# Seeding the PEER accumulators with the residual on TensorE, and reworking the final norm, its output staging and its store and reload bookkeeping

A Trainium2 kernel in raw Bass, reviewed for correctness before it was run.

## The reference

~~~python
import jax, jax.numpy as jnp
from jax import lax
import numpy as np
D_MODEL = 1024
BATCH = 1
SEQ = 1024
DEPTH = 1
D_MIX = D_MODEL
RET_HEADS = 4
RET_QK_DIM = 64
RET_V_DIM = 128
RET_QK = RET_HEADS * RET_QK_DIM
RET_WIDTH = RET_HEADS * RET_V_DIM
GDN_HEADS = 4
GDN_HEAD_DIM = 128
GDN_WIDTH = GDN_HEADS * GDN_HEAD_DIM
CONV_K = 4
CONV_CH = 3 * GDN_WIDTH
CHUNK = 128
ROPE_BASE = 10000.0
NORM_EPS = 1e-6
PEER_HEADS = 8
PEER_KEYS = 128
PEER_EXPERTS = PEER_KEYS * PEER_KEYS
PEER_QDIM = 256
PEER_HALF = PEER_QDIM // 2
PEER_TOPK = 16
PEER_BLOCK = 128
SPLITS = (RET_QK, RET_QK, RET_WIDTH, RET_WIDTH, GDN_WIDTH, GDN_WIDTH, GDN_WIDTH, GDN_WIDTH, GDN_HEADS, GDN_HEADS)
IN_COLS = sum(SPLITS)
kernel_name = 'hybrid_retention_gdn_peer'
def _rmsnorm(x, w):
    xf = x.astype(jnp.float32)
    y = xf * lax.rsqrt(jnp.mean(xf * xf, axis=-1, keepdims=True) + NORM_EPS)
    return (y * w.astype(jnp.float32)).astype(x.dtype)
def _heads(t, n_heads):
    b, t_len, _ = t.shape
    return t.reshape(b, t_len, n_heads, -1).transpose(0, 2, 1, 3)
def _rope(t):
    t_len, d = t.shape[-2], t.shape[-1]
    half = d // 2
    inv = ROPE_BASE ** (-jnp.arange(half, dtype=jnp.float32) / half)
    ang = jnp.arange(t_len, dtype=jnp.float32)[:, None] * inv[None, :]
    cos, sin = jnp.cos(ang), jnp.sin(ang)
    t1, t2 = t[..., :half], t[..., half:]
    return jnp.concatenate([t1 * cos - t2 * sin, t1 * sin + t2 * cos], axis=-1)
def _retention(q, k, v):
    b, h, t_len, dk = q.shape
    n = t_len // CHUNK
    lg = jnp.log1p(-jnp.exp2(-5.0 - jnp.arange(h, dtype=jnp.float32)))
    k = k * (dk ** -0.5)
    q = q.reshape(b, h, n, CHUNK, dk)
    k = k.reshape(b, h, n, CHUNK, dk)
    v = v.reshape(b, h, n, CHUNK, -1)
    idx = jnp.arange(CHUNK, dtype=jnp.float32)
    diff = idx[:, None] - idx[None, :]
    decay = jnp.where(diff >= 0, jnp.exp(lg[:, None, None] * jnp.maximum(diff, 0.0)), 0.0)
    scores = jnp.einsum('bhnid,bhnjd->bhnij', q, k) * decay[None, :, None]
    intra = jnp.einsum('bhnij,bhnje->bhnie', scores, v)
    k_dec = k * jnp.exp(lg[:, None] * (CHUNK - 1.0 - idx))[None, :, None, :, None]
    chunk_kv = jnp.einsum('bhncd,bhnce->nbhde', k_dec, v)
    chunk_decay = jnp.exp(lg * CHUNK)[None, :, None, None]
    def step(state, kv):
        return state * chunk_decay + kv, state
    _, s_prev = lax.scan(step, jnp.zeros_like(chunk_kv[0]), chunk_kv)
    q_dec = q * jnp.exp(lg[:, None] * (idx + 1.0))[None, :, None, :, None]
    inter = jnp.einsum('bhncd,nbhde->bhnce', q_dec, s_prev)
    return (intra + inter).reshape(b, h, t_len, -1)
def _gated_delta_rule(q, k, v, g, beta):
    b, h, t_len, dk = q.shape
    dv = v.shape[-1]
    n = t_len // CHUNK
    q = (q * (dk ** -0.5)).reshape(b, h, n, CHUNK, dk)
    k = k.reshape(b, h, n, CHUNK, dk)
    v = v.reshape(b, h, n, CHUNK, dv)
    g = g.reshape(b, h, n, CHUNK)
    beta = beta.reshape(b, h, n, CHUNK)
    gc = jnp.cumsum(g, axis=-1)
    causal = jnp.tril(jnp.ones((CHUNK, CHUNK), dtype=bool))
    strict = jnp.tril(jnp.ones((CHUNK, CHUNK), dtype=bool), -1)
    gdiff = gc[..., :, None] - gc[..., None, :]
    lmask = jnp.where(causal, jnp.exp(jnp.where(causal, gdiff, 0.0)), 0.0)
    kb = k * beta[..., None]
    kkt = jnp.einsum('bhnid,bhnjd->bhnij', kb, k) * lmask
    m = jnp.eye(CHUNK, dtype=kkt.dtype) + jnp.where(strict, kkt, 0.0)
    rhs = jnp.concatenate([v * beta[..., None], kb * jnp.exp(gc)[..., None]], axis=-1)
    sol = lax.linalg.triangular_solve(m, rhs, left_side=True, lower=True, unit_diagonal=True)
    u, w = sol[..., :dv], sol[..., dv:]
    attn = jnp.einsum('bhnid,bhnjd->bhnij', q, k) * lmask
    q_dec = q * jnp.exp(gc)[..., None]
    glast = gc[..., -1:]
    k_st = k * jnp.exp(glast - gc)[..., None]
    dec = jnp.exp(glast[..., 0])
    xs = tuple(jnp.moveaxis(t, 2, 0) for t in (q_dec, attn, u, w, k_st, dec))
    def step(state, inp):
        qd, at, uc, wc, ks, dc = inp
        v_new = uc - jnp.einsum('bhcd,bhde->bhce', wc, state)
        o = jnp.einsum('bhcd,bhde->bhce', qd, state) + jnp.einsum('bhij,bhje->bhie', at, v_new)
        state = state * dc[..., None, None] + jnp.einsum('bhcd,bhce->bhde', ks, v_new)
        return state, o
    s0 = jnp.zeros((b, h, dk, dv), dtype=q.dtype)
    _, o = lax.scan(step, s0, xs)
    return jnp.moveaxis(o, 0, 2).reshape(b, h, t_len, dv)
def _causal_short_conv(x, w):
    ch = x.shape[-1]
    return lax.conv_general_dilated(x, w[:, None, :], window_strides=(1,), padding=[(CONV_K - 1, 0)],
                                    dimension_numbers=('NWC', 'WIO', 'NWC'), feature_group_count=ch)
def _peer(h, wq, sub_keys, u_tab, v_tab):
    b, t_len, d = h.shape
    hb = h.reshape(-1, PEER_BLOCK, d)
    def block(xb):
        q = (xb @ wq).reshape(PEER_BLOCK, PEER_HEADS, 2, PEER_HALF)
        s = jnp.einsum('thpd,hpkd->thpk', q, sub_keys).astype(jnp.float32)
        s1, i1 = lax.top_k(s[:, :, 0], PEER_TOPK)
        s2, i2 = lax.top_k(s[:, :, 1], PEER_TOPK)
        cand = (s1[..., :, None] + s2[..., None, :]).reshape(PEER_BLOCK, PEER_HEADS, -1)
        cid = (i1[..., :, None] * PEER_KEYS + i2[..., None, :]).reshape(PEER_BLOCK, PEER_HEADS, -1)
        best, pos = lax.top_k(cand, PEER_TOPK)
        ids = jnp.take_along_axis(cid, pos, axis=-1).reshape(PEER_BLOCK, -1)
        gate = jax.nn.softmax(best, axis=-1).reshape(PEER_BLOCK, -1)
        act = jax.nn.gelu(jnp.einsum('tkd,td->tk', u_tab[ids], xb).astype(jnp.float32), approximate=False)
        return jnp.einsum('tk,tkd->td', (gate * act).astype(xb.dtype), v_tab[ids])
    return lax.map(block, hb).reshape(b, t_len, d)
def setup_inputs(seed: int = 0) -> dict:
    key = jax.random.key(seed)
    ks = jax.random.split(key, 16)
    f32 = jnp.float32
    def nrm(k, shape, scale):
        return jax.random.normal(k, shape, f32) * scale
    x = nrm(ks[0], (BATCH, SEQ, D_MODEL), 1.0)
    ln1_w = 1.0 + nrm(ks[1], (DEPTH, D_MODEL), 0.02)
    w_in = nrm(ks[2], (DEPTH, D_MODEL, IN_COLS), D_MODEL ** -0.5)
    ret_norm_w = 1.0 + nrm(ks[3], (DEPTH, RET_WIDTH), 0.02)
    conv_w = nrm(ks[4], (DEPTH, CONV_K, CONV_CH), CONV_K ** -0.5)
    A_log = jnp.log(jax.random.uniform(ks[5], (DEPTH, GDN_HEADS), f32, 1.0, 16.0))
    dt = jnp.exp(jax.random.uniform(ks[6], (DEPTH, GDN_HEADS), f32, np.log(1e-3), np.log(1e-1)))
    dt_bias = dt + jnp.log(-jnp.expm1(-dt))
    gdn_norm_w = 1.0 + nrm(ks[7], (DEPTH, GDN_HEAD_DIM), 0.02)
    w_out = nrm(ks[8], (DEPTH, D_MIX, D_MODEL), D_MIX ** -0.5)
    ln2_w = 1.0 + nrm(ks[9], (DEPTH, D_MODEL), 0.02)
    peer_wq = nrm(ks[10], (DEPTH, D_MODEL, PEER_HEADS * PEER_QDIM), D_MODEL ** -0.5)
    peer_keys = nrm(ks[11], (DEPTH, PEER_HEADS, 2, PEER_KEYS, PEER_HALF), PEER_HALF ** -0.5)
    peer_u = nrm(ks[12], (DEPTH, PEER_EXPERTS, D_MODEL), D_MODEL ** -0.5)
    peer_v = nrm(ks[13], (DEPTH, PEER_EXPERTS, D_MODEL), PEER_HEADS ** -0.5)
    lnf_w = 1.0 + nrm(ks[14], (D_MODEL,), 0.02)
    return {'x': x, 'ln1_w': ln1_w, 'w_in': w_in, 'ret_norm_w': ret_norm_w, 'conv_w': conv_w,
            'A_log': A_log, 'dt_bias': dt_bias, 'gdn_norm_w': gdn_norm_w, 'w_out': w_out,
            'ln2_w': ln2_w, 'peer_wq': peer_wq, 'peer_keys': peer_keys, 'peer_u': peer_u,
            'peer_v': peer_v, 'lnf_w': lnf_w}
def reference(x, ln1_w, w_in, ret_norm_w, conv_w, A_log, dt_bias, gdn_norm_w, w_out,
              ln2_w, peer_wq, peer_keys, peer_u, peer_v, lnf_w):
    f32 = jnp.float32
    offsets = [int(o) for o in np.cumsum(SPLITS)[:-1]]
    for l in range(DEPTH):
        h = _rmsnorm(x, ln1_w[l])
        proj = (h @ w_in[l]).astype(f32)
        rq, rk, rv, rg, gq, gk, gv, gz, ga, gb = jnp.split(proj, offsets, axis=-1)
        q_r = _rope(_heads(rq, RET_HEADS))
        k_r = _rope(_heads(rk, RET_HEADS))
        o_r = _retention(q_r, k_r, _heads(rv, RET_HEADS))
        mu = jnp.mean(o_r, axis=-1, keepdims=True)
        var = jnp.mean(jnp.square(o_r - mu), axis=-1, keepdims=True)
        o_r = ((o_r - mu) * lax.rsqrt(var + NORM_EPS)).transpose(0, 2, 1, 3).reshape(x.shape[0], x.shape[1], RET_WIDTH)
        y_r = o_r * ret_norm_w[l].astype(f32) * jax.nn.silu(rg)
        qkv = jax.nn.silu(_causal_short_conv(jnp.concatenate([gq, gk, gv], axis=-1), conv_w[l].astype(f32)))
        cq, ck, cv = jnp.split(qkv, 3, axis=-1)
        q_g = _heads(cq, GDN_HEADS)
        k_g = _heads(ck, GDN_HEADS)
        q_g = q_g * lax.rsqrt(jnp.sum(q_g * q_g, axis=-1, keepdims=True) + NORM_EPS)
        k_g = k_g * lax.rsqrt(jnp.sum(k_g * k_g, axis=-1, keepdims=True) + NORM_EPS)
        g_dec = -jnp.exp(A_log[l].astype(f32)) * jax.nn.softplus(ga + dt_bias[l].astype(f32))
        beta = jax.nn.sigmoid(gb)
        o_g = _gated_delta_rule(q_g, k_g, _heads(cv, GDN_HEADS),
                                g_dec.transpose(0, 2, 1), beta.transpose(0, 2, 1))
        o_g = _rmsnorm(o_g.transpose(0, 2, 1, 3), gdn_norm_w[l].astype(f32))
        y_g = o_g.reshape(x.shape[0], x.shape[1], GDN_WIDTH) * jax.nn.silu(gz)
        mixed = jnp.concatenate([y_r, y_g], axis=-1).astype(x.dtype)
        x = x + mixed @ w_out[l]
        h2 = _rmsnorm(x, ln2_w[l])
        x = x + _peer(h2, peer_wq[l], peer_keys[l], peer_u[l], peer_v[l])
    return _rmsnorm(x, lnf_w)
_drawn_inputs = setup_inputs
def setup_inputs(seed=0):
    import zlib
    import numpy as np
    out = dict(_drawn_inputs(seed))
    spreads = {}
    factors = {'ret_norm_w': 43.566, 'gdn_norm_w': 40.732, 'lnf_w': 23.71, 'ln2_w': 17.854}
    for name, (base, spread) in spreads.items():
        noise = np.random.default_rng([zlib.crc32(name.encode()), seed]).standard_normal(out[name].shape)
        drawn = base * np.exp(spread * noise) if base else spread * noise
        out[name] = __import__('jax').numpy.asarray(drawn.astype(out[name].dtype))
    for name, factor in factors.items():
        out[name] = (out[name] * factor).astype(out[name].dtype)
    return out
~~~

## The kernel before

This version passed the check below.

Parts that the change does not touch are left out, as marked.

~~~python
from contextlib import ExitStack
import concourse.bass as bass
import numpy as np
from concourse import mybir
ALU = mybir.AluOpType
ACT = mybir.ActivationFunctionType
AX = mybir.AxisListType.X
F32 = mybir.dt.float32
U32 = mybir.dt.uint32
P = 128
D = 1024
KT = D // P
SEQ = 1024
NCH = SEQ // P
H = 4
DV = 128
EPS = 1e-6
WB = 256
IN_BLOCKS, OUT_BLOCKS, Q_BLOCKS = 14, 4, 8
BLOCKS = IN_BLOCKS + OUT_BLOCKS + Q_BLOCKS
PH, TOPK, KEYS = 8, 16, 128
SLOTS = PH * TOPK
PAIRS = SLOTS // 2
STEPS = NCH * PAIRS
LAG = 1
FINISH = 3
RING = 10
DIAGS = 6
DOTS = 16
LEVELS = 7
LOWEST = -3.0e38
CANDS = 4 * TOPK + (TOPK - 4) * 4
TAB = 1 + 1 + 1 + LEVELS + H
BANKS = 6
KIND = ["start", "alone"] + ["first", "second"] * ((NCH - 2) // 2)
GROUPS = [[(0, 1), (1, 2), (2, 4), (4, PH)] if n == 0 else [(0, 2), (2, 4), (4, PH)]
          for n in range(NCH)]
EARLY = ["w0", "w1"] + [f"uv{i}" for i in (8, 9, 0, 1, 2, 3, 4, 5, 6, 7)]
BUFFER = [EARLY[k % len(EARLY)] for k in range(BLOCKS)]
IN_NAMES = ("gk", "gq", "gv", "rqk", "rv", "rg", "gz")
LATE_NAMES, LATE_EVENTS = IN_NAMES[3:], ("qk_in", "vr_in", "gR_in", "gG_in")
AHEAD = {"start": (0,), "alone": (0,), "first": (0, 1), "second": ()}
# ... lines 43 to 88 left out
KINDS = ("start", "alone", "first", "second")
USES = {kind: uses_of(kind) for kind in KINDS}
NUSES = {kind: len(USES[kind]) for kind in KINDS}
def started(per, n):
    return sum(per[KIND[m]] for m in range(n))
ALL_USES = [(n, *u) for n in range(NCH) for u in USES[KIND[n]]]
PLACE = {(n, u[0]): started(NUSES, n) + i for n in range(NCH) for i, u in enumerate(USES[KIND[n]])}
# ... lines 96 to 106 left out
LAST_FILL = last_fills()
# ... lines 108 to 112 left out
LAST_EARLY = {i: max((k for k, b in enumerate(BUFFER) if b == f"uv{i}"), default=None) for i in range(RING)}
FILL = {4: 4, 5: 2, 7: 8, 8: 2, **{mark: 4 for mark in range(9, 21)}, 21: 3, 22: 3, 23: 10}
FIRST_Q = IN_BLOCKS + OUT_BLOCKS
# ... lines 116 to 121 left out
PIECES = ([2, 2.3, 1.7, 1, 1.6, 1.2, 2, 1.5]
          + [1.2, 0.8, 0.7, 0.8, 1.3, 0.8, 1.2, 0.8, 0.7, 0.8, 0.5, 0.8] + [0.6, 0.8, 1.4, 0.6]
          + [1.15, 1.15, 1.15, 1.15] + [0.8, 0.8] + [1.15, 1.15, 1.15, 1.15])
WINDOW = {"first": (16, 14), "second": (12, 8), None: (12, 8)}
# ... lines 126 to 134 left out
class Stream:
    def __init__(self, peer_turn, parts=1, known=lambda step: True):
        self.peer_turn, self.parts, self.known, self.done = peer_turn, parts, known, 0
    def __call__(self, place):
# ... lines 139 to 158 left out
def build(nc, x, w, w_ab, keysT, uv_tab, cols, rows, head_rows, tables, rope, qdec, small, out):
    with ExitStack() as ctx:
        def sb(name, shape, dt=F32):
            return ctx.enter_context(nc.sbuf_tensor(name, [P, *shape], dt))
        def sem(name):
            return ctx.enter_context(nc.semaphore(name))
# ... lines 165 to 205 left out
        cmask = sb("decayT", [H, P])
        kst = rowbuf[:, 512:1024].rearrange("p (h t) -> p h t", t=P)
        vnew = area[:, 8:10, :].rearrange("p a (b t) -> p (a b) t", t=P)
        wT = area[:, 6:8, :].rearrange("p a (b t) -> p (a b) t", t=P)
# ... lines 210 to 230 left out
        iota_f = sb("iota_f", [TOPK])
        uv = [sb(f"uv{i}", [2, D]) for i in range(RING)]
        h2 = [sb(f"h2_{i}", [2, D]) for i in range(2)]
        ids = [sb(f"ids{i}", [2, PAIRS], U32) for i in range(2)]
        gate = [sb(f"gate{i}", [2, PAIRS]) for i in range(2)]
        dots = sb("dots", [DOTS])
        gelu = sb("gelu", [2, 2])
        gated = sb("gated", [2, 2, P // 2])
        diag = sb("diag", [DIAGS, P // 2])
        bank = [ctx.enter_context(nc.psum_tensor(f"bank{i}", [P, 512], F32)) for i in range(BANKS + 2)]
        queue = [(bank[i], None) for i in range(BANKS)]
        bank_of, sums = {}, [bank[BANKS:]]
        y_ps = sums[0]
        per_chunk = {
            "ss1": 1, "sqrt1": 1, "rstd1": 1, "x_norm": 1, "rot": 1, "ret_qd": 1, "ret_out_ready": 1, "sqrt_ret": 1,
            "ret_mixed": 1, "conv_done": 3, "silu_conv": 3, "sq": 1, "beta_k": 1, "sp_in": 1, "exp_ab": 1,
            "ln_ab": 1, "beta_g": 1, "diff": 1, "kk_sums": 1, "exp_diff": 1, "small_exp": 1, "kst_scale": 1, "qd": 1,
            "kbe": 1, "T_init": 1, "gdn_ss": 1, "sqrt_gdn": 1, "mixed": 1, "ss2": 1, "sqrt2": 1, "rstd2": 1,
            "gated": PAIRS, "gelu": PAIRS, "y_sum": 2, "yss": 1, "sqrt_y": 1, "y_out": 1,
        }
        for _, e, m, _, _ in USES["start"] + USES["alone"]:
            per_chunk[e] = m
        S = {e: sem(e) for e in per_chunk}
        gate_in, gate_exp, routed, weighed = sem("gate_in"), sem("gate_exp"), sem("routed"), sem("weighed")
        full = sem("bank_full")
        late_made = sem("late_made")
        ahead_loaded, x2_loaded = sem("ahead_loaded"), sem("x2_loaded")
        const_in, x_loaded, y_stored = sem("const_in"), sem("x_loaded"), sem("y_stored")
        start_up, other_half = sem("start_up"), sem("other_half")
        w_loaded = [sem(f"w_loaded{i}") for i in range(2)]
        w_free = sem("w_free")
        early_loaded = [sem(f"early_loaded{i}") for i in range(RING)]
        uv_loaded = [sem(f"uv_loaded{i}") for i in range(RING)]
        u_used, v_used, diag_made = sem("u_used"), sem("v_used"), sem("diag_made")
        mix_chain, peer_chain = sem("mix_chain"), sem("peer_chain")
        late_in, rope_loaded = sem("late_in"), sem("rope_loaded")
        N_FIRST, N_CONST, N_LATE = 2, 5, 4
        first_in = sem("first_in")
        def event(name, n, i=0):
            return S[name], n * per_chunk[name] + i + 1 - (name == "wT")
        def event_before(name, n):
            return S[name], n * per_chunk[name]
        def filled(eng, name, c):
            eng.wait_ge(full, PLACE[c.n, name] + 1)
            return bank_of[c.n, name]
        def follows(eng, name, n):
            if n > 0:
                eng.wait_ge(*event_before(name, n))
        def chosen(n, g):
            return sum(len(groups) for groups in GROUPS[0:n]) + g + 1
        def group_of(n, pair):
            return next((g for g, (a, _) in enumerate(GROUPS[n]) if a * TOPK // 2 == pair), None)
        def consumed(k):
            if k == FIRST_Q:
                return full, PLACE[0, "q0a"] + 1
            if k % 2 == 0:
                return w_free, k // 2 + 1 - (k > FIRST_Q)
            if LAST_FILL[k // 2] is None:
                return late_made, k // 2 - 2
            return full, LAST_FILL[k // 2] + 1
        def weight_home(k):
            i = int(BUFFER[k][-1])
            if BUFFER[k][0] == "w":
                return wbuf[i][:, :, :], w_loaded[i]
            return uv[i][:, :, :].rearrange("p z (k c) -> p (z k) c", c=WB), early_loaded[i]
        block = ctx.enter_context(nc.Block())
        @block.sync
        def _(sp):
            sp.dma_start(rowbuf[:, :], x[0]).then_inc(x_loaded, 16)
            sp.dma_start(ident, tables[:, 0, :]).then_inc(first_in, 16)
            sp.dma_start(lnT[:, :, :], cols[:, 0:2 * KT].rearrange("p (z k) -> p z k", z=2)).then_inc(first_in, 16)
            loads = [0]
            def weights(blocks):
                for b in blocks:
                    k = loads[0]
                    loads[0] += 1
                    if earlier(k) is not None:
                        sp.wait_ge(*consumed(earlier(k)))
                    into, loaded = weight_home(k)
                    sp.dma_start(into, w[b]).then_inc(loaded, 16)
            weights(range(2))
            for dst, src in ((w_ab_sb[:, :, :], w_ab), (headsb[:, :], head_rows.partition_broadcast(P)),
                             (conv_w[:, :, :], cols[:, 2 * KT:2 * KT + 48].rearrange("p (c j) -> p c j", j=4)),
                             (tab[:, 1:, :], tables[:, 1:, :]), (normw[:, :], cols[:, 2 * KT + 48:])):
                sp.dma_start(dst, src).then_inc(const_in, 16)
            for n in range(NCH):
                c = Chunk(n)
                if n >= 2:
                    sp.wait_ge(*event("rot", n - 2))
                sp.dma_start(ropes[:, n % 2, :, :], rope[n]).then_inc(rope_loaded, 16)
                if c.kind == "first":
                    sp.dma_start(x_ahead, x[n + 1]).then_inc(ahead_loaded, 16)
                if c.kind != "second":
                    weights(range(2 if n == 0 else 0, IN_BLOCKS))
                if n >= 2:
                    sp.wait_ge(y_stored, 16 * (n - 1))
                sp.dma_start(acc[n % 2][:, :], x[n]).then_inc(x2_loaded, 16)
                weights(range(IN_BLOCKS, BLOCKS))
                if n + 1 < NCH and KIND[n + 1] != "second":
                    sp.wait_ge(*event("ss2", n))
                    sp.dma_start(rowbuf[:, :], x[n + 1]).then_inc(x_loaded, 16)
        @block.gpsimd
        def _(pool):
            nc.gpsimd.iota(ids[0][:, 0, 0:TOPK], [[1, TOPK]], base=0, channel_multiplier=0).then_inc(start_up, 1)
            pool.wait_ge(start_up, 1)
            nc.gpsimd.tensor_copy(iota_f[:, :], ids[0][:, 0, 0:TOPK]).then_inc(start_up, 1)
            for step in range(STEPS):
                n, pair = divmod(step, PAIRS)
                if group_of(n, pair) is not None:
                    pool.wait_ge(routed, chosen(n, group_of(n, pair)))
                for j in range(2):
                    i = 2 * step + j
                    if i >= RING:
                        pool.wait_ge(v_used, (i - RING) // 2 + 1)
                    else:
                        pool.wait_ge(*consumed(LAST_EARLY[i]))
                    nc.gpsimd.indirect_dma_start(
                        out=uv[i % RING][:, :, :].rearrange("p z d -> p (z d)"), out_offset=None, in_=uv_tab,
                        in_offset=bass.IndirectOffsetOnAxis(ap=ids[n % 2][:, j, pair:pair + 1], axis=0)
                    ).then_inc(uv_loaded[i % RING], 16)
        @block.tensor
        def _(pe):
            pe.wait_ge(first_in, 16 * N_FIRST)
            mm, tr = nc.tensor.matmul, nc.tensor.transpose
            def peer_turn(step):
                s = step - LAG
                if s < 0:
                    return
                if s % PAIRS == 0 and s > 0:
                    sums.append([])
                    for _ in range(2):
                        free, freed = queue.pop(0)
                        pe.wait_ge(*event(*freed))
                        sums[-1].append(free)
                    queue.extend((sums[-2][j], ("y_sum", s // PAIRS - 1, j)) for j in range(2))
                if s == 0:
                    pe.wait_ge(*event("x2", 0, 1))
                pe.wait_ge(diag_made, s + 1)
                for z in range(2):
                    for j in range(2):
                        i = 2 * s + j
                        done = mm(sums[s // PAIRS][z][64 * j:64 * j + 64, :], diag[:, i % DIAGS, :],
                                  uv[i % RING][:, 1, 512 * z:512 * z + 512], start=(s % PAIRS == 0),
                                  stop=(s % PAIRS == PAIRS - 1), skip_group_check=True)
                done.then_inc(v_used, 1)
            upto = Stream(peer_turn)
            used, blk = [0], [0]
            def take(n, name):
                u = used[0]
                assert ALL_USES[u][:2] == (n, name), (ALL_USES[u], n, name)
                used[0] += 1
                free, freed = queue.pop(0)
                if freed is not None:
                    pe.wait_ge(*event(*freed))
                _, _, taken, _, i, ahead = ALL_USES[u]
                queue.append((free, (taken, n + ahead, i)))
                bank_of[n, name] = free
                return free
            def given(ins):
                ins.then_inc(full, 1)
            def transposes(n, name, src, count):
                b = take(n, name)
                for i in range(count):
                    last = tr(b[:, P * i:P * i + P], src(i), ident)
                given(last)
            def weight_block():
# ... lines 397 to 412 left out
            def rows_product(b, half_, wb, src):
                for k in range(KT):
                    last = mm(b[:, WB * half_:WB * half_ + WB], src[:, k, :], wb[:, k, :],
                              start=(k == 0), stop=(k == KT - 1))
                return last
            def cols_product(b, half_, wb, src):
                for i in range(2):
                    o = P * (2 * half_ + i)
                    for k in range(KT):
                        last = mm(b[:, o:o + P], wb[:, k, P * i:P * i + P], src[:, k, :],
                                  start=(k == 0), stop=(k == KT - 1))
                return last
# ... lines 425 to 518 left out
            def mix(c, dealt):
# ... lines 520 to 655 left out
                for j in range(2):
                    pe.wait_ge(*event("x2", n, j))
                    transposes(n, f"h2T{j}", lambda i: acc[n % 2][:, P * (4 * j + i):P * (4 * j + i) + P], 4)
                turn()
# ... lines 660 to 671 left out
            def replicate(n):
                for i in range(4):
                    b, t0 = take(n, f"rep{i}"), 64 * (i // 2)
                    for k in range(4):
                        for q in range(2):
                            last = mm(b[64 * q:64 * q + 64, P * k:P * k + P], actT[:, 4 * (i % 2) + k, t0:t0 + 64],
                                      ident, start=True, stop=True)
                    given(last)
            def nothing():
# ... lines 681 to 690 left out
            def route(n, at):
# ... lines 692 to 700 left out
                if n == 0:
                    inputs(Chunk(1), lambda f: at(0.15 + 0.85 * f))
                elif n + 1 < NCH and KIND[n + 1] != "second":
                    inputs(Chunk(n + 1), at)
            chunks(upto, route, mix)
            assert used[0] == len(ALL_USES) and blk[0] == 2 * len(LAST_FILL)
        @block.scalar
        def _(act):
            A = nc.scalar.activation
            def peer_turn(step):
                if step < STEPS:
                    n, pair = divmod(step, PAIRS)
                    if group_of(n, pair) is not None:
                        act.wait_ge(weighed, chosen(n, group_of(n, pair)))
                    for j in range(2):
                        made = A(gated[:, step % 2, j, :], stack, ACT.Copy, scale=gate[n % 2][:, j, pair:pair + 1])
                    made.then_inc(S["gated"], 1)
                    act.wait_ge(u_used, 2 * step + 2)
                    d0 = 2 * step % DOTS
                    A(gelu[:, step % 2, :], dots[:, d0:d0 + 2], ACT.Gelu).then_inc(S["gelu"], 1)
                    if 2 * step >= DIAGS:
                        act.wait_ge(v_used, step - DIAGS // 2 + 1)
                    act.wait_ge(S["gated"], step + 1)
                    act.wait_ge(S["gelu"], step + 1)
                    for j in range(2):
                        made = A(diag[:, (2 * step + j) % DIAGS, :], gated[:, step % 2, j, :], ACT.Copy,
                                 scale=gelu[:, step % 2, j:j + 1])
                    made.then_inc(diag_made, 1)
                if step % PAIRS == FINISH and step > FINISH:
                    finish(step // PAIRS - 1)
            def finish(n):
                act.wait_ge(*event("y_sum", n, 1))
                A(h2[n % 2][:, 0, :], acc[n % 2][:, :], ACT.Square, accum_out=st[:, 60:61]).then_inc(S["yss"], 1)
                act.wait_ge(*event("yss", n))
                A(st[:, 59:60], st[:, 60:61], ACT.Sqrt, bias=eps_col[:, 0:1], scale=1.0 / D).then_inc(S["sqrt_y"], 1)
                act.wait_ge(*event("y_out", n))
                act.dma_start(out[n], acc[n % 2][:, :]).then_inc(y_stored, 16)
            upto = Stream(peer_turn)
            def heads(ap):
                return ap[:, :].rearrange("p (h t) -> p h t", t=P)
            def put(name, use, dst, c, f=ACT.Copy, **kw):
                A(dst, heads(filled(act, use, c)), f, **kw).then_inc(S[name], 1)
            def columns(name, use, dst, scale, c):
                b = filled(act, use, c)
                for i in range(4):
                    last = A(dst(i), b[:, P * i:P * i + P], ACT.Copy, scale=scale(i))
                last.then_inc(S[name], 1)
            def inputs(c, at):
                n, ahead = c.n, c.ahead
                at(0.14)
                if n == 0:
                    act.wait_ge(start_up, 3)
                    A(st[:, 84:85], eps_col[:, 0:1], ACT.Sqrt)
                mine = slice(0, D // 2 if n == 0 else D)
                junk = actT[:, :, :].rearrange("p k t -> p (k t)")
                for a in ahead:
                    if a:
                        act.wait_ge(ahead_loaded, 16 * c.pair + 16)
                        act.wait_ge(*event("ss1", n))
                    else:
                        act.wait_ge(x_loaded, 16 * c.rows_loads)
                    A(junk, x_ahead if a else rowbuf[:, :], ACT.Square, accum_out=st[:, 61 * a:61 * a + 1]
                      ).then_inc(S["ss1"], 1)
                for a in ahead:
                    act.wait_ge(*event("ss1", n + a))
                    A(st[:, 61 * a + 1:61 * a + 2], st[:, 61 * a:61 * a + 1], ACT.Sqrt, bias=eps_col[:, 0:1], scale=1.0 / D
                      ).then_inc(S["sqrt1"], 1)
                at(0.20 if n < 2 else 0.24)
                for a in ahead:
                    rows_in = x_ahead if a else rowbuf[:, :]
                    act.wait_ge(*event("rstd1", n + a))
                    A(rows_in[:, mine], rows_in[:, mine], ACT.Copy, scale=st[:, 61 * a + 2:61 * a + 3]
                      ).then_inc(S["x_norm"], 1)
                if n == 0:
# ... lines 775 to 822 left out
            def softplus(c):
                act.wait_ge(*event("ab_in", c.n))
                act.wait_ge(*event("sp_in", c.n))
                A(st[:, 8:12], st[:, 4:8], ACT.Exp)
                A(st[:, 12:16], ab[c.set][:, 1, :], ACT.Exp, scale=-1.0).then_inc(S["exp_ab"], 1)
                act.wait_ge(*event("exp_ab", c.n))
                A(st[:, 16:20], st[:, 8:12], ACT.Ln, bias=1.0).then_inc(S["ln_ab"], 1)
            def mix(c, turn):
                n = c.n
# ... lines 832 to 834 left out
                def roots():
                    b = filled(act, "ss", c)
                    A(st[:, root][:, 0:H], b[:, 0:H], ACT.Sqrt, bias=eps_col[:, 1:2], scale=float(DV))
                    act.wait_ge(*event("kk_sums", n))
                    A(st[:, root][:, H:2 * H], st[:, 88:92], ACT.Sqrt, bias=eps_col[:, 0:1]).then_inc(S["norm_in"], 1)
                def decays():
                    act.wait_ge(*event("diff", n))
# ... lines 842 to 850 left out
                act.wait_ge(*event("silu_conv", n, 1))
                A(norms[:, 0:4, :], conv[:, 0:4, :], ACT.Square).then_inc(S["sq"], 1)
                turn()
                if n == 0:
# ... lines 855 to 870 left out
                for i in range(1, LEVELS):
# ... lines 872 to 876 left out
                    if i == 3 + later:
                        act.wait_ge(*event("ret_out_ready", n))
                        A(st[:, 28:32], mv[:, :, 1], ACT.Sqrt, bias=eps_col[:, 0:1]).then_inc(S["sqrt_ret"], 1)
                    turn()
                def mixed_in(j):
# ... lines 882 to 899 left out
                act.wait_ge(*event("gdn_ss", n))
                A(st[:, 32:36], st[:, 52:56], ACT.Sqrt, bias=eps_col[:, 0:1], scale=1.0 / DV).then_inc(S["sqrt_gdn"], 1)
                turn()
                for j in range(2):
# ... lines 904 to 913 left out
                turn()
                act.wait_ge(*event("x2", n, 1))
                A(rowbuf[:, :], acc[n % 2][:, :], ACT.Square, accum_out=st[:, 0:1]).then_inc(S["ss2"], 1)
                act.wait_ge(*event("ss2", n))
                A(st[:, 1:2], st[:, 0:1], ACT.Sqrt, bias=eps_col[:, 0:1], scale=1.0 / D).then_inc(S["sqrt2"], 1)
                if n == 0:
                    act.wait_ge(late_in, 16 * N_LATE)
# ... lines 921 to 934 left out
                put("qT", "q1", qT[:, 4:8, :], c)
            def two(c, name, use, dst, scale=1.0):
                A(dst, heads(filled(act, use, c))[:, 0:2, :], ACT.Copy, scale=scale).then_inc(S[name], 1)
            def put_scores(c, j):
                act.wait_ge(*event("rstd2", c.n))
                put("scores", f"s{j}", scores[:, 4 * j:4 * j + 4, :], c, scale=rstd2)
            def replicated(c):
                for i in range(4):
                    A(h2[c.n % 2][:, i // 2, 512 * (i % 2):512 * (i % 2) + 512], filled(act, f"rep{i}", c)[:, :], ACT.Copy,
                      scale=st[:, 86 + i // 2:87 + i // 2]).then_inc(S["rep"], 1)
            def gates(n, g):
                act.wait_ge(gate_in, chosen(n, g))
                some = slice(*GROUPS[n][g])
                A(best[:, some, :], best[:, some, :], ACT.Exp).then_inc(gate_exp, 1)
            def route(n, move):
# ... lines 950 to 952 left out
                def at(f):
                    while waiting and waiting[0][0] <= f:
                        place, g = waiting.pop(0)
                        move(place)
# ... lines 957 to 972 left out
                    put("qT", "q2", qT[:, 8:12, :], c)
                    at(3.3 / length(n))
                    put_scores(c, 2)
                    at(4.2 / length(n))
                    put("qT", "q3", qT[:, 12:16, :], c)
                    at(5.3 / length(n))
                    put_scores(c, 3)
                    replicated(c)
                if n == 0:
                    inputs(Chunk(1), lambda f: at(0.15 + 0.85 * f))
                elif n + 1 < NCH and KIND[n + 1] != "second":
                    inputs(Chunk(n + 1), at)
                at(1)
            chunks(upto, route, mix)
            finish(NCH - 1)
            act.wait_ge(y_stored, 16 * NCH)
        @block.vector
        def _(dve):
            V = nc.vector
            links = [0]
            V.memset(state_g[:, :, :], 0.0)
            V.memset(state_r[:, :, :], 0.0)
            V.memset(conv_in[0][:, :, 0:3], 0.0)
            dve.wait_ge(start_up, 2)
            V.memset(eps_col[:, 1:2], DV * EPS)
            V.memset(eps_col[:, 0:1], EPS).then_inc(start_up, 1)
            dve.wait_ge(start_up, 3)
            chosen_pairs = [0]
            def peer_turn(step, j):
                n, pair = divmod(step, PAIRS)
                if step < STEPS:
                    assert chosen_pairs[0] > step
                    i = 2 * step + j
                    if pair == 0:
                        dve.wait_ge(*event("rep", n, 2 * j + 1))
                    dve.wait_ge(uv_loaded[i % RING], 16 * (i // RING + 1))
                    u = uv[i % RING][:, 0, :]
                    V.tensor_tensor_reduce(out=u, in0=u, in1=h2[n % 2][:, j, :], scale=1.0, scalar=0.0, op0=ALU.mult,
                                           op1=ALU.add, accum_out=dots[:, i % DOTS:i % DOTS + 1]).then_inc(u_used, 1)
                if step < STEPS and pair == FINISH and n > 0 and j == 1:
                    add_sums(n - 1)
                if step < STEPS and pair == FINISH + 1 and n > 0 and j == 1:
                    finish(n - 1)
            def add_sums(n):
                y = acc[n % 2]
                dve.wait_ge(v_used, PAIRS * (n + 1))
                for j in range(2):
                    V.tensor_tensor(y[:, 512 * j:512 * j + 512], sums[n][j][:, :], y[:, 512 * j:512 * j + 512], ALU.add
                                    ).then_inc(S["y_sum"], 1)
            def finish(n):
                y = acc[n % 2]
                dve.wait_ge(*event("sqrt_y", n))
                V.reciprocal(st[:, 57:58], st[:, 59:60]).then_inc(peer_chain, 1)
                dve.wait_ge(peer_chain, n + 1)
                V.scalar_tensor_tensor(y[:, :], y[:, :], st[:, 57:58], lnf_row[:, :], ALU.mult, ALU.mult
                                       ).then_inc(S["y_out"], 1)
            upto = Stream(peer_turn, 2, lambda step: step >= STEPS or step < chosen_pairs[0])
            def link(ins):
                links[0] += 1
                ins.then_inc(mix_chain, 1)
                dve.wait_ge(mix_chain, links[0])
            def heads(ap):
                return ap[:, :].rearrange("p (h t) -> p h t", t=P)
            def by_head(ap, k=P):
                return ap.unsqueeze(2).broadcast_to([P, ap.shape[1], k])
            def each_head(ap):
                return ap.unsqueeze(1).broadcast_to([P, H, P])
            def half_columns(z, use, name):
                b = filled(dve, use, Chunk(0))
                for i in range(4):
                    last = V.tensor_scalar(actT[:, 4 + i, :], b[:, P * i:P * i + P], lnT[:, z, 4 + i:5 + i], None, ALU.mult)
                last.then_inc(S[name], 1)
            def mix(c, turn):
# ... lines 1046 to 1048 left out
                dve.wait_ge(*event("ab_in", n))
                link(V.tensor_tensor(st[:, 52:56], ab[c.set][:, 0, :], dt_bias, ALU.add))
                link(V.tensor_scalar(st[:, 4:8], st[:, 52:56], -1.0, None, ALU.mult))
                V.tensor_tensor(st[:, 4:8], st[:, 4:8], st[:, 52:56], ALU.min).then_inc(S["sp_in"], 1)
                def convolve(part):
                    dve.wait_ge(*event(f"conv_in{part}", n))
                    for j in range(4):
                        for i in range(4 * part, 4 * part + 4):
# ... lines 1057 to 1059 left out
                            else:
                                last = V.scalar_tensor_tensor(dst, src, conv_w[:, i, j:j + 1], dst, ALU.mult, ALU.add)
                        link(last)
                    here, there = conv_in[c.set], conv_in[int(c.kind == "first")]
# ... lines 1064 to 1070 left out
                link(V.tensor_scalar(st[:, 4:8], st[:, 52:56], 0.0, None, ALU.max))
                V.tensor_scalar(st[:, 12:16], st[:, 12:16], 1.0, None, ALU.add)
                link(V.tensor_tensor(st[:, 4:8], st[:, 4:8], st[:, 16:20], ALU.add))
                V.scalar_tensor_tensor(st[:, 20:24], st[:, 4:8], -1.0, exp_a[:, :], ALU.mult, ALU.mult)
                link(V.reciprocal(st[:, 24:28], st[:, 12:16]))
# ... lines 1076 to 1100 left out
                link(V.tensor_tensor(st[:, 52:56], st[:, 24:28], st[:, of_k], ALU.mult))
                V.tensor_tensor(TT[:, :, :], each_head(ident), by_head(st[:, 52:56]), ALU.mult).then_inc(S["beta_k"], 1)
                dve.wait_ge(*event("exp_diff", n))
                V.tensor_tensor(st[:, 36:40], st[:, 36:40], st[:, 52:56], ALU.mult)
# ... lines 1105 to 1119 left out
                link(V.tensor_tensor(TT[:, :, :], NT[:, :, :], each_head(level_mask[0]), ALU.mult))
                V.tensor_tensor(TT[:, :, :], each_head(ident), TT[:, :, :], ALU.subtract).then_inc(S["T_init"], 1)
                V.tensor_tensor(attnT[:, :, :], heads(filled(dve, "qk", c)), cmask[:, :, :], ALU.mult
                                ).then_inc(S["attn"], 1)
# ... lines 1124 to 1233 left out
                for j in range(2):
# ... lines 1235 to 1241 left out
                    V.tensor_tensor(x2[:, 512 * j:512 * j + 512], made[:, :],
                                    x2[:, 512 * j:512 * j + 512], ALU.add).then_inc(S["x2"], 1)
                turn()
                if n == 0:
# ... lines 1246 to 1256 left out
            def route(n, at):
# ... lines 1258 to 1262 left out
                if n < 0:
                    reciprocals()
                    other = slice(D // 2, D)
                    dve.wait_ge(*event("rstd1", 0))
                    V.tensor_scalar(rowbuf[:, other], rowbuf[:, other], st[:, 2:3], None, ALU.mult).then_inc(other_half, 1)
                    dve.wait_ge(first_in, 16 * N_FIRST)
                    half_columns(0, "xT1", "hT")
# ... lines 1270 to 1295 left out
                for g, (a, z) in enumerate(GROUPS[n]):
# ... lines 1297 to 1309 left out
                    for a0, a1, width, at_ in ((0, 4, TOPK, 0), (4, TOPK, 4, 4 * TOPK)):
                        last = V.tensor_tensor(
                            cand[:, heads4, at_:at_ + (a1 - a0) * width].rearrange("p h (a b) -> p h a b", b=width),
                            pairs[:, :, 0, a0:a1].unsqueeze(3).broadcast_to([P, nh, a1 - a0, width]),
                            pairs[:, :, 1, 0:width].unsqueeze(2).broadcast_to([P, nh, a1 - a0, width]), ALU.add)
                    link(last)
                    piece(2)
# ... lines 1317 to 1325 left out
                    link(V.scalar_tensor_tensor(pos_f[:, 0, mine], pos_f[:, 1, mine], -12.0, pos_f[:, 0, mine],
                                                ALU.add, ALU.max))
                    link(V.tensor_scalar(pos_f[:, 1, mine], pos_f[:, 0, mine], 4.0, 48.0, ALU.mult, ALU.add))
                    link(V.scalar_tensor_tensor(pos_f[:, 1, mine], pos_f[:, 0, mine], 16.0, pos_f[:, 1, mine],
                                                ALU.mult, ALU.min))
                    link(V.tensor_tensor(pos_f[:, 1, mine], flat_pos[:, mine], pos_f[:, 1, mine], ALU.subtract))
                    piece(2)
                    for part in range(2):
# ... lines 1334 to 1338 left out
                        piece(3)
                        link(V.tensor_reduce(sel[:, part, mine], pk, AX, ALU.add))
                        piece(1.5)
                    here = slice(TOPK // 2 * a, TOPK // 2 * z)
                    quarters = [(q, j, slice(64 * q, 64 * q + 64), slice(64 * j, 64 * j + 64)) for q in range(2) for j in range(2)]
                    for q, j, into, of in quarters:
                        places = [sel[of, part, mine].rearrange("p (s q) -> p q s", q=2)[:, q, :] for part in range(2)]
                        last = V.scalar_tensor_tensor(ids[n % 2][into, j, here], places[0], float(KEYS), places[1],
                                                      ALU.mult, ALU.add)
                    last.then_inc(routed, 1)
                    dve.wait_ge(gate_exp, chosen(n, g))
                    link(V.tensor_reduce(st[:, here4], best[:, heads4, :], AX, ALU.add))
                    link(V.reciprocal(st[:, here4], st[:, here4]))
                    for q, j, into, of in quarters:
                        last = V.tensor_tensor(
                            gate[n % 2][into, j, here].rearrange("p (h k) -> p h k", k=TOPK // 2),
                            best[of, heads4, :].rearrange("p h (k q) -> p h q k", q=2)[:, :, q, :],
                            st[of, here4].unsqueeze(2).broadcast_to([P // 2, nh, TOPK // 2]), ALU.mult)
                    last.then_inc(weighed, 1)
                    dve.wait_ge(weighed, chosen(n, g))
                    chosen_pairs[0] += TOPK // 2 * nh
                    piece(2)
            chunks(upto, route, mix)
            add_sums(NCH - 1)
            finish(NCH - 1)
def shape_tables():
    i = np.arange(P)
    tables = np.zeros((P, TAB, P), np.float32)
    tables[:, 0] = np.eye(P)
    tables[:, 1] = i[:, None] <= i[None, :]
    tables[:, 2] = 1.0
    for l in range(LEVELS):
        r, c = i[:, None] >> l, i[None, :] >> l
        join = (r % 2 == 1) & (c == r - 1)
        tables[:, 3 + l] = join.T if l == 0 else join
    lg = np.log1p(-np.exp2(-5.0 - np.arange(H)))
    diff = (i[None, :] - i[:, None]).astype(np.float64)
    for h in range(H):
        tables[:, 3 + LEVELS + h] = np.where(diff >= 0, np.exp(lg[h] * np.maximum(diff, 0)), 0) * 64 ** -0.5
    inv = np.float32(10000.0) ** (-np.arange(32, dtype=np.float32) / np.float32(32))
    ang = (np.arange(SEQ, dtype=np.float32)[:, None] * inv[None, :].astype(np.float32)).reshape(NCH, P, 32)
    rope = np.stack([np.cos(ang.astype(np.float64)), np.sin(ang.astype(np.float64))], 2).astype(np.float32)
    of = np.array([[2 * j + p // 64 for j in range(2)] for p in range(P)])
# ... lines 1382 to 1384 left out
    small = np.concatenate([small, np.tile(np.eye(P // 2), (2, 1))], 1)
    return tables, rope, qdec, np.ascontiguousarray(small, np.float32)
def kernel(**inputs):
# ... lines 1388 to 1401 left out
    arrays = {
        "x": a["x"].reshape(NCH, P, D), "w": w, "w_ab": w_ab,
        "keysT": a["peer_keys"][0].reshape(16, KEYS, P).transpose(2, 0, 1),
        "uv_tab": np.concatenate([a["peer_u"][0], a["peer_v"][0]], 1), "cols": cols,
        "rows": a["lnf_w"], "head_rows": head_rows,
        "tables": tables, "rope": rope, "qdec": qdec, "small": small,
    }
    nc = bacc.Bacc("TRN2", target_bir_lowering=False, num_devices=1, dynamic_dma_scratch_size=4096)
    arrays = {k: np.ascontiguousarray(v) for k, v in arrays.items()}
    args = [nc.dram_tensor(k, v.shape, mybir.dt.from_np(v.dtype), kind="ExternalInput").ap() for k, v in arrays.items()]
    args.append(nc.dram_tensor("y", (NCH, P, D), F32, kind="ExternalOutput").ap())
# ... lines 1413 to 1416 left out
~~~

## The change

The residual `x2` is put into the two PEER accumulation banks by an identity matmul at the start of each chunk, so VectorE no longer adds the sums to `acc`. ScalarE takes the sum of squares straight from PSUM, one bank at a time, and VectorE scales the banks directly into a staging buffer. Because `acc[n % 2]` is free once the seed has been taken, chunk n is staged in the other `acc` buffer, or in `rowbuf` for the last chunk. The result leaves as two half-row stores, and the next `x` load can start earlier.

~~~diff
--- before.py
+++ after.py
@@ -245,9 +245,9 @@
             "ss1": 1, "sqrt1": 1, "rstd1": 1, "x_norm": 1, "rot": 1, "ret_qd": 1, "ret_out_ready": 1, "sqrt_ret": 1,
             "ret_mixed": 1, "conv_done": 3, "silu_conv": 3, "sq": 1, "beta_k": 1, "sp_in": 1, "exp_ab": 1,
             "ln_ab": 1, "beta_g": 1, "diff": 1, "kk_sums": 1, "exp_diff": 1, "small_exp": 1, "kst_scale": 1, "qd": 1,
             "kbe": 1, "T_init": 1, "gdn_ss": 1, "sqrt_gdn": 1, "mixed": 1, "ss2": 1, "sqrt2": 1, "rstd2": 1,
-            "gated": PAIRS, "gelu": PAIRS, "y_sum": 2, "yss": 1, "sqrt_y": 1, "y_out": 1,
+            "gated": PAIRS, "gelu": PAIRS, "yss": 3, "sqrt_y": 1, "y_out": 2,
         }
         for _, e, m, _, _ in USES["start"] + USES["alone"]:
             per_chunk[e] = m
         S = {e: sem(e) for e in per_chunk}
@@ -261,8 +261,9 @@
         w_free = sem("w_free")
         early_loaded = [sem(f"early_loaded{i}") for i in range(RING)]
         uv_loaded = [sem(f"uv_loaded{i}") for i in range(RING)]
         u_used, v_used, diag_made = sem("u_used"), sem("v_used"), sem("diag_made")
+        x2_taken = sem("x2_taken")
         mix_chain, peer_chain = sem("mix_chain"), sem("peer_chain")
         late_in, rope_loaded = sem("late_in"), sem("rope_loaded")
         N_FIRST, N_CONST, N_LATE = 2, 5, 4
         first_in = sem("first_in")
@@ -287,8 +288,10 @@
                 return w_free, k // 2 + 1 - (k > FIRST_Q)
             if LAST_FILL[k // 2] is None:
                 return late_made, k // 2 - 2
             return full, LAST_FILL[k // 2] + 1
+        def stage(n):
+            return acc[(n + 1) % 2] if n + 1 < NCH else rowbuf
         def weight_home(k):
             i = int(BUFFER[k][-1])
             if BUFFER[k][0] == "w":
                 return wbuf[i][:, :, :], w_loaded[i]
@@ -321,10 +324,12 @@
                 if c.kind == "first":
                     sp.dma_start(x_ahead, x[n + 1]).then_inc(ahead_loaded, 16)
                 if c.kind != "second":
                     weights(range(2 if n == 0 else 0, IN_BLOCKS))
-                if n >= 2:
-                    sp.wait_ge(y_stored, 16 * (n - 1))
+                if n == 2:
+                    sp.wait_ge(x2_taken, 1)
+                if n >= 3:
+                    sp.wait_ge(y_stored, 32 * (n - 2))
                 sp.dma_start(acc[n % 2][:, :], x[n]).then_inc(x2_loaded, 16)
                 weights(range(IN_BLOCKS, BLOCKS))
                 if n + 1 < NCH and KIND[n + 1] != "second":
                     sp.wait_ge(*event("ss2", n))
@@ -361,17 +366,22 @@
                     for _ in range(2):
                         free, freed = queue.pop(0)
                         pe.wait_ge(*event(*freed))
                         sums[-1].append(free)
-                    queue.extend((sums[-2][j], ("y_sum", s // PAIRS - 1, j)) for j in range(2))
-                if s == 0:
-                    pe.wait_ge(*event("x2", 0, 1))
+                    queue.extend((sums[-2][j], ("y_out", s // PAIRS - 1, j)) for j in range(2))
+                if s % PAIRS == 0:
+                    n = s // PAIRS
+                    pe.wait_ge(*event("x2", n, 1))
+                    for z in range(2):
+                        taken = mm(sums[n][z][:, :], ident, acc[n % 2][:, 512 * z:512 * z + 512], start=True, stop=False,
+                                   skip_group_check=True)
+                    taken.then_inc(x2_taken, 1)
                 pe.wait_ge(diag_made, s + 1)
                 for z in range(2):
                     for j in range(2):
                         i = 2 * s + j
                         done = mm(sums[s // PAIRS][z][64 * j:64 * j + 64, :], diag[:, i % DIAGS, :],
-                                  uv[i % RING][:, 1, 512 * z:512 * z + 512], start=(s % PAIRS == 0),
+                                  uv[i % RING][:, 1, 512 * z:512 * z + 512], start=False,
                                   stop=(s % PAIRS == PAIRS - 1), skip_group_check=True)
                 done.then_inc(v_used, 1)
             upto = Stream(peer_turn)
             used, blk = [0], [0]
@@ -728,14 +738,21 @@
                     made.then_inc(diag_made, 1)
                 if step % PAIRS == FINISH and step > FINISH:
                     finish(step // PAIRS - 1)
             def finish(n):
-                act.wait_ge(*event("y_sum", n, 1))
-                A(h2[n % 2][:, 0, :], acc[n % 2][:, :], ACT.Square, accum_out=st[:, 60:61]).then_inc(S["yss"], 1)
-                act.wait_ge(*event("yss", n))
-                A(st[:, 59:60], st[:, 60:61], ACT.Sqrt, bias=eps_col[:, 0:1], scale=1.0 / D).then_inc(S["sqrt_y"], 1)
-                act.wait_ge(*event("y_out", n))
-                act.dma_start(out[n], acc[n % 2][:, :]).then_inc(y_stored, 16)
+                y = stage(n)
+                act.wait_ge(v_used, PAIRS * (n + 1))
+                if n + 1 < NCH:
+                    act.wait_ge(x2_taken, n + 2)
+                A(y[:, 0:512], sums[n][0][:, :], ACT.Square, accum_out=st[:, 58:59]).then_inc(S["yss"], 1)
+                A(y[:, 512:1024], sums[n][1][:, :], ACT.Square, accum_out=st[:, 60:61]).then_inc(S["yss"], 1)
+                act.wait_ge(*event("yss", n, 0))
+                A(st[:, 56:57], st[:, 58:59], ACT.Identity, bias=eps_col[:, 0:1], scale=1.0 / D).then_inc(S["yss"], 1)
+                act.wait_ge(*event("yss", n, 2))
+                A(st[:, 59:60], st[:, 60:61], ACT.Sqrt, bias=st[:, 56:57], scale=1.0 / D).then_inc(S["sqrt_y"], 1)
+                for j in range(2):
+                    act.wait_ge(*event("y_out", n, j))
+                    act.dma_start(out[n][:, 512 * j:512 * j + 512], y[:, 512 * j:512 * j + 512]).then_inc(y_stored, 16)
             upto = Stream(peer_turn)
             def heads(ap):
                 return ap[:, :].rearrange("p (h t) -> p h t", t=P)
             def put(name, use, dst, c, f=ACT.Copy, **kw):
@@ -984,9 +1001,9 @@
                     inputs(Chunk(n + 1), at)
                 at(1)
             chunks(upto, route, mix)
             finish(NCH - 1)
-            act.wait_ge(y_stored, 16 * NCH)
+            act.wait_ge(y_stored, 32 * NCH)
         @block.vector
         def _(dve):
             V = nc.vector
             links = [0]
@@ -1008,25 +1025,18 @@
                     dve.wait_ge(uv_loaded[i % RING], 16 * (i // RING + 1))
                     u = uv[i % RING][:, 0, :]
                     V.tensor_tensor_reduce(out=u, in0=u, in1=h2[n % 2][:, j, :], scale=1.0, scalar=0.0, op0=ALU.mult,
                                            op1=ALU.add, accum_out=dots[:, i % DOTS:i % DOTS + 1]).then_inc(u_used, 1)
-                if step < STEPS and pair == FINISH and n > 0 and j == 1:
-                    add_sums(n - 1)
                 if step < STEPS and pair == FINISH + 1 and n > 0 and j == 1:
                     finish(n - 1)
-            def add_sums(n):
-                y = acc[n % 2]
-                dve.wait_ge(v_used, PAIRS * (n + 1))
-                for j in range(2):
-                    V.tensor_tensor(y[:, 512 * j:512 * j + 512], sums[n][j][:, :], y[:, 512 * j:512 * j + 512], ALU.add
-                                    ).then_inc(S["y_sum"], 1)
             def finish(n):
-                y = acc[n % 2]
+                y = stage(n)
                 dve.wait_ge(*event("sqrt_y", n))
                 V.reciprocal(st[:, 57:58], st[:, 59:60]).then_inc(peer_chain, 1)
                 dve.wait_ge(peer_chain, n + 1)
-                V.scalar_tensor_tensor(y[:, :], y[:, :], st[:, 57:58], lnf_row[:, :], ALU.mult, ALU.mult
-                                       ).then_inc(S["y_out"], 1)
+                for j in range(2):
+                    V.scalar_tensor_tensor(y[:, 512 * j:512 * j + 512], sums[n][j][:, :], st[:, 57:58],
+                                           lnf_row[:, 512 * j:512 * j + 512], ALU.mult, ALU.mult).then_inc(S["y_out"], 1)
             upto = Stream(peer_turn, 2, lambda step: step >= STEPS or step < chosen_pairs[0])
             def link(ins):
                 links[0] += 1
                 ins.then_inc(mix_chain, 1)
@@ -1358,9 +1368,8 @@
                     dve.wait_ge(weighed, chosen(n, g))
                     chosen_pairs[0] += TOPK // 2 * nh
                     piece(2)
             chunks(upto, route, mix)
-            add_sums(NCH - 1)
             finish(NCH - 1)
 def shape_tables():
     i = np.arange(P)
     tables = np.zeros((P, TAB, P), np.float32)
~~~

## The check

The check is the build for the chip, then a run in the instruction-level simulator with its race detector on. The run must end, and the outputs must be finite and agree with the reference within bounds. The ways it can end:

A. it passes
B. a data race: two accesses to the same memory (SBUF, PSUM or DRAM) that nothing orders, a PSUM bank conflict among them
C. a semaphore race: a wait that different increments can meet, or an increment or clear that is not ordered with a wait and can change what the wait sees
D. deadlock or hang: instructions wait on each other for ever, whether the build finds the cycle, the simulator stops, or the run times out
E. NaN or inf turns up in an output or on the way
F. wrong values: finite, but they differ from the reference by more than the check allows
G. a read of memory that was never written or still holds another tile's data, or an access out of bounds
H. the build refuses the kernel: no space, an operand or instruction that the hardware rules do not allow, or a check of the builder such as low-precision accumulation
I. the chip stops the program with an error

## The review, before the run

**PSUM accumulation.** The seed `mm(sums[n][z][:, :], ident, acc[n % 2]..., start=True, stop=False)` covers all 128 partitions and 512 columns of its bank. It therefore clears and sets every written bit. The later 64-partition matmuls use `start=False` and add, which is correct. The PSUM page of the Trainium skill says to put a nonzero seed through the PE in this way or to add it after evacuation. `x2` is awaited with `event("x2", n, 1)`.

**Bank reuse.** ScalarE reads the banks after `v_used >= PAIRS*(n+1)`. VectorE reads them after `sqrt_y`, which follows both squares. PE retakes them only after `y_out(n, j)`. No two engines share a bank.

**Possible deadlock.** The old banks now return at DVE step 4 instead of step 3, and they also need ScalarE's `finish`. After `s = (n+1)*PAIRS`, four queue entries lie ahead of them. Up to its Sqrt, `finish(n)` needs from other engines only `x2_taken >= n+2` and `v_used`, and both are issued before that point. DVE step 4 needs `v_used >= PAIRS*(n+1)`, which is already met. A cycle would need ScalarE or VectorE to want a fifth fill before that step. The margin is smaller than before, and the schedule lines are not all visible.

**Staging buffer.** `stage(n) = acc[(n+1) % 2]` is written after `x2_taken >= n+2`, so the seed and the earlier `h2T` transposes have read it. ScalarE's own `ss2` read is earlier and awaited. `rowbuf` is idle after `ss2(7)`.

**Statistics.** `yss` counts three per chunk. The Identity waits for 3n+1 and the Sqrt for 3n+3, all from one engine. The result is sqrt((a+b)/D + eps), as the reference requires. Columns 56 and 58 show no other use in the visible code. `y_out` counts two, and its waits match.

**Reload of `acc`.** Loading x[n] must follow the store of chunk n-3. For n = 2, `x2_taken >= 1` suffices, and SP has already waited on `ss2(0)`. For n >= 3 the wait is `sp.wait_ge(y_stored, 32 * (n - 2))`. As a total this is right: chunks 0 to n-3 give 32(n-2).

**Which increments meet that wait.** This is the place to trust least.
- In the old code the wait at n covered chunk n-2. Chunk n-1's store could not be issued until x[n] had been loaded, because `finish(n-1)` follows `x2(n)`. No later store could contribute.
- Now `finish(n-2)` needs x2_taken >= n, the seed of chunk n-1, which depends only on the load of x[n-1]. Nothing makes it wait for SP's wait in iteration n.
- Nothing makes it wait for chunk n-3's stores either. ScalarE issues `act.dma_start(...).then_inc(y_stored, 16)` and waits on `y_stored` only at the very end.

Take n = 3. SP waits for 32, meaning both halves of chunk 0. Chunk 1's stores are issued at step 131, after the seed of chunk 1 (x2_taken 2) and of chunk 2 (x2_taken 3). Neither depends on this SP wait. If half of chunk 0 were late, 16 from it and 16 from chunk 1 would also make 32. SP would then overwrite `acc[1]` while chunk 0's second half was still being read. The same holds for n = 4 to 7.

In time the stores are about 64 steps apart, so values would probably be right. The order rests on timing alone. The DMA page of the Trainium skill says completion is not FIFO per issuing engine and asks for one semaphore per in-flight slot. The rest of this kernel does that with `w_loaded[i]`, `uv_loaded[i]` and `early_loaded[i]`. A semaphore per parity of n would close it. The change passes only if the detector treats stores on one ScalarE queue as ordered.

**Other checks.** `x2_loaded` stays ordered: for n >= 2 because chunk n-1's last Q weights need its earlier ones consumed, after `x2(n-1)`, and for n = 1 because SP has waited on `ss2(0)`. The semaphore count is unchanged. The VectorE op has one PSUM input. The shapes match.

A 0.31, B 0.05, C 0.48, D 0.08, E 0.01, F 0.03, G 0.01, H 0.02, I 0.01.

Forecast: C

## The result

The version failed with a semaphore race.

~~~text
SemaphoreRace: Activation (I-14119) increments semaphore 181:y_stored from 32 to 48 and is not ordered after SP (I-220)'s wait for it >= 32, which can be met by Activation (I-13402) (incremented it to 16), Activation (I-13404) (incremented it to 32) and also by Activation (I-13404) (incremented it to 32) and this update: on hardware the wait may pass after either.
~~~

## The repair

A later version passed the same check. Against the failing version:

~~~diff
--- before.py
+++ after.py
@@ -249,19 +249,19 @@
             "gated": PAIRS, "gelu": PAIRS, "yss": 3, "sqrt_y": 1, "y_out": 2,
         }
         for _, e, m, _, _ in USES["start"] + USES["alone"]:
             per_chunk[e] = m
         S = {e: sem(e) for e in per_chunk}
         gate_in, gate_exp, routed, weighed = sem("gate_in"), sem("gate_exp"), sem("routed"), sem("weighed")
         full = sem("bank_full")
         late_made = sem("late_made")
         ahead_loaded, x2_loaded = sem("ahead_loaded"), sem("x2_loaded")
-        const_in, x_loaded, y_stored = sem("const_in"), sem("x_loaded"), sem("y_stored")
+        const_in, x_loaded, y_stored = sem("const_in"), sem("x_loaded"), [sem(f"y_stored{i}") for i in range(2)]
         start_up, other_half = sem("start_up"), sem("other_half")
         w_loaded = [sem(f"w_loaded{i}") for i in range(2)]
         w_free = sem("w_free")
         early_loaded = [sem(f"early_loaded{i}") for i in range(RING)]
         uv_loaded = [sem(f"uv_loaded{i}") for i in range(RING)]
         u_used, v_used, diag_made = sem("u_used"), sem("v_used"), sem("diag_made")
         x2_taken = sem("x2_taken")
         mix_chain, peer_chain = sem("mix_chain"), sem("peer_chain")
         late_in, rope_loaded = sem("late_in"), sem("rope_loaded")
@@ -322,19 +322,19 @@
                     sp.wait_ge(*event("rot", n - 2))
                 sp.dma_start(ropes[:, n % 2, :, :], rope[n]).then_inc(rope_loaded, 16)
                 if c.kind == "first":
                     sp.dma_start(x_ahead, x[n + 1]).then_inc(ahead_loaded, 16)
                 if c.kind != "second":
                     weights(range(2 if n == 0 else 0, IN_BLOCKS))
                 if n == 2:
                     sp.wait_ge(x2_taken, 1)
                 if n >= 3:
-                    sp.wait_ge(y_stored, 32 * (n - 2))
+                    sp.wait_ge(y_stored[(n - 3) % 2], 32 * ((n - 3) // 2 + 1))
                 sp.dma_start(acc[n % 2][:, :], x[n]).then_inc(x2_loaded, 16)
                 weights(range(IN_BLOCKS, BLOCKS))
                 if n + 1 < NCH and KIND[n + 1] != "second":
                     sp.wait_ge(*event("ss2", n))
                     sp.dma_start(rowbuf[:, :], x[n + 1]).then_inc(x_loaded, 16)
         @block.gpsimd
         def _(pool):
             nc.gpsimd.iota(ids[0][:, 0, 0:TOPK], [[1, TOPK]], base=0, channel_multiplier=0).then_inc(start_up, 1)
             pool.wait_ge(start_up, 1)
@@ -745,19 +745,19 @@
                     act.wait_ge(x2_taken, n + 2)
                 A(y[:, 0:512], sums[n][0][:, :], ACT.Square, accum_out=st[:, 58:59]).then_inc(S["yss"], 1)
                 A(y[:, 512:1024], sums[n][1][:, :], ACT.Square, accum_out=st[:, 60:61]).then_inc(S["yss"], 1)
                 act.wait_ge(*event("yss", n, 0))
                 A(st[:, 56:57], st[:, 58:59], ACT.Identity, bias=eps_col[:, 0:1], scale=1.0 / D).then_inc(S["yss"], 1)
                 act.wait_ge(*event("yss", n, 2))
                 A(st[:, 59:60], st[:, 60:61], ACT.Sqrt, bias=st[:, 56:57], scale=1.0 / D).then_inc(S["sqrt_y"], 1)
                 for j in range(2):
                     act.wait_ge(*event("y_out", n, j))
-                    act.dma_start(out[n][:, 512 * j:512 * j + 512], y[:, 512 * j:512 * j + 512]).then_inc(y_stored, 16)
+                    act.dma_start(out[n][:, 512 * j:512 * j + 512], y[:, 512 * j:512 * j + 512]).then_inc(y_stored[n % 2], 16)
             upto = Stream(peer_turn)
             def heads(ap):
                 return ap[:, :].rearrange("p (h t) -> p h t", t=P)
             def put(name, use, dst, c, f=ACT.Copy, **kw):
                 A(dst, heads(filled(act, use, c)), f, **kw).then_inc(S[name], 1)
             def columns(name, use, dst, scale, c):
                 b = filled(act, use, c)
                 for i in range(4):
                     last = A(dst(i), b[:, P * i:P * i + P], ACT.Copy, scale=scale(i))
@@ -996,19 +996,20 @@
                     put_scores(c, 3)
                     replicated(c)
                 if n == 0:
                     inputs(Chunk(1), lambda f: at(0.15 + 0.85 * f))
                 elif n + 1 < NCH and KIND[n + 1] != "second":
                     inputs(Chunk(n + 1), at)
                 at(1)
             chunks(upto, route, mix)
             finish(NCH - 1)
-            act.wait_ge(y_stored, 32 * NCH)
+            for i in range(2):
+                act.wait_ge(y_stored[i], 16 * NCH)
         @block.vector
         def _(dve):
             V = nc.vector
             links = [0]
             V.memset(state_g[:, :, :], 0.0)
             V.memset(state_r[:, :, :], 0.0)
             V.memset(conv_in[0][:, :, 0:3], 0.0)
             dve.wait_ge(start_up, 2)
             V.memset(eps_col[:, 1:2], DV * EPS)
~~~

## Why

**The fault.** One semaphore, `y_stored`, counts the stores of all chunks, and SP's wait on it now lags one chunk further behind than before.

The failing lines are `sp.wait_ge(y_stored, 32 * (n - 2))` on SP and `act.dma_start(out[n][:, 512 * j:512 * j + 512], ...).then_inc(y_stored, 16)` on ScalarE. SP wants the stores of chunks 0 to n-3 landed before it loads `x[n]` into `acc[n % 2]`. That buffer is `stage(n-3)`. The total is right, but a total does not say which stores arrived.

**Reading the message.** A wait for 32 is the trip n = 3, since 32 * (3 - 2) = 32. Each `finish` issues two stores of 16. ScalarE's first three increments are therefore chunk 0's first half (to 16), chunk 0's second half (to 32) and chunk 1's first half (32 to 48). These are I-13402, I-13404 and I-14119. The intended way to 32 is the first two. The tool's other way is I-13404 plus I-14119, with chunk 0's first half still outstanding.

**Why nothing orders them.** ScalarE issues chunk 1's stores in `finish(1)`, called at step 2 * 64 + 3 = 131.
- `finish(1)` waits for `x2_taken` to reach 3, which is the seed of chunk 2. That seed needs the load of `x[2]`.
- SP issues that load in trip 2, before its wait in trip 3. Nothing in the chain needs SP to pass the wait.
- ScalarE does not wait for chunk 0's stores either. Its only wait on `y_stored` is the last one.

If the wait passes early, SP loads `x[3]` into `acc[1]` while a store of chunk 0 may still be reading `acc[1]`.

**Why the old version was ordered.** SP waited for chunk n-2's store before loading `x[n]`. Chunk n-1's store came from `finish(n-1)`, which followed DVE's `rep` wait for chunk n and so the load of `x[n]`. No later increment could meet the wait. In both versions the store of chunk n-2 needs the load of `x[n-1]` but not that of `x[n]`. The old wait counted that store; the loosened wait does not, so it became a later increment that can stand in for a missing one. By the same reasoning trips 4 to 7 are exposed too, though the tool names only one.

**The repair.** Two lines remove the fault. The store increments `y_stored[n % 2]`, and SP waits for `y_stored[(n - 3) % 2]` to reach `32 * ((n - 3) // 2 + 1)`.
- For n = 3 to 7 these waits are 32, 32, 64, 64 and 96, on semaphores 0, 1, 0, 1, 0. Each equals everything issued on that semaphore through chunk n-3.
- The next increment on the same semaphore is from chunk n-1. `finish(n-1)` waits for `x2_taken` to reach n + 1, the seed of chunk n, which needs `x[n]`. SP loads `x[n]` after the wait.

The repair is a cure, because a passed wait now means that chunk n-3's two stores have landed. The declaration of two semaphores supports it. The final loop over `y_stored[i]` with `16 * NCH` is only bookkeeping: four chunks of 32 make 128 on each. The failing version's final wait for 256 needed every increment and was not at fault.

**Unrelated lines.** The repair leaves the identity seed, the squares read from PSUM and the `yss` counts as they were, and that version passed.

**Not settled.** Splitting each store into halves shapes the message but is probably not the cause. With one store per chunk and the same lag, chunk 1's store alone could meet the wait (not run). Whether the failing version gave right values is not shown.

## On a chip

Yes, in principle: the Trainium skill's DMA page says that transfers through different SDMA engines are not ordered and that a wait on a semaphore shared by two transfers in flight can pass before the earlier one has landed. Here SP could then overwrite `acc[1]` under chunk 0's store and put wrong rows in the output. The two chunks' stores are issued about 64 steps apart, so it would probably be rare; no run on a chip is shown.

## The review in hindsight

The review forecast C and named the wait, the trip and the combination of increments that the tool reported.

The deciding step was to leave the correct total aside and ask which other stores could be in flight at the wait: "`finish(n-2)` needs x2_taken >= n, the seed of chunk n-1, which depends only on the load of x[n-1]." In the old code the wait counted chunk n-2's store, and chunk n-1's store could not precede the load of `x[n]`. The comparison showed that the loosened wait leaves chunk n-2's store out of its count while nothing orders that store after the wait. Its proposed cure, one semaphore per parity of n, is the repair that was made.

Its remaining doubt about this wait was whether the detector treats stores on one ScalarE queue as ordered. The message shows that it does not. The review's example left the second half of chunk 0 late, while the message leaves out the first half; the hazard is the same.

## What to carry to other kernels

When a change loosens a wait on a DMA semaphore so that it covers an older transfer, list every later transfer on that semaphore that can be issued before the wait passes. A correct total is not enough: if a later completion can stand in for a missing earlier one, the wait does not prove that the buffer is free. Give each slot that can be in flight its own semaphore, and check that the next increment on it depends on the wait having passed.
